# A change to a kernel

A Trainium2 kernel in raw Bass. Each change is traced through the code before it is run; then its result is given, and at the end why.

## The inputs

From the reference program:

~~~python
D_MODEL = 1024
BATCH = 1
SEQ = 256
DEPTH = 2
CTX_LEN = 256
GRID_W = 64
N_MIXERS = 2
N_LAYERS_A = (DEPTH + 1) // 2
N_LAYERS_B = DEPTH // 2
BRANCH_WIDTH = D_MODEL
DA_HEAD_DIM = 64
DA_HEADS = BRANCH_WIDTH // (2 * DA_HEAD_DIM)
DA_QK_WIDTH = DA_HEADS * 2 * DA_HEAD_DIM
DA_IN_WIDTH = 2 * DA_QK_WIDTH + 2 * BRANCH_WIDTH
GQ_HEAD_DIM = 128
GQ_HEADS = BRANCH_WIDTH // GQ_HEAD_DIM
GQ_KV_HEADS = 2
GQ_Q_WIDTH = GQ_HEADS * GQ_HEAD_DIM
GQ_KV_WIDTH = GQ_KV_HEADS * GQ_HEAD_DIM
GQ_IN_WIDTH = GQ_Q_WIDTH + 2 * GQ_KV_WIDTH + BRANCH_WIDTH
ROPE_THETA = 10000.0
Q_BLOCK = 128
NORM_EPS = 1e-6
DEPTH_2 = 1
CHUNK = 64
HEAD_DIM = 64
MIX_WIDTH = D_MODEL
A_WIDTH = MIX_WIDTH // 2
B_WIDTH = MIX_WIDTH - A_WIDTH
A_HEADS = A_WIDTH // HEAD_DIM
B_HEADS = B_WIDTH // HEAD_DIM
KV_LATENT = 128
IDX_HEADS = 4
IDX_DIM = 32
TOPK_MAX = 256
NUM_BUCKETS = 32
MAX_DISTANCE = 128
ROPE_BASE = 10000.0
RMS_EPS = 1e-6
GN_EPS = 1e-5
IN_WIDTH = sum(IN_SIZES)
_drawn_inputs = setup_inputs
def setup_inputs(seed=0):
    out = dict(first_inputs(seed))
    for name, value in second_inputs(seed + 1).items():
        if name != "x":
            out[name + "_2"] = value
    return out
def setup_inputs(seed=0):
    import zlib
    import numpy as np
    out = dict(_drawn_inputs(seed))
    spreads = {}
    factors = {'b_qk_g': 3.729,
     'q_norm_w_2': 8.0,
     'k_norm_w_2': 8.0,
     'kv_norm_w_2': 8.0,
     'rel_bias_2': 14.674,
     'ret_gn_w_2': 103.063,
     'ret_gn_b_2': 93.225,
     'norm2_w_2': 13.773}
    for name, (base, spread) in spreads.items():
        noise = np.random.default_rng([zlib.crc32(name.encode()), seed]).standard_normal(out[name].shape)
        drawn = base * np.exp(spread * noise) if base else spread * noise
        out[name] = __import__('jax').numpy.asarray(drawn.astype(out[name].dtype))
    for name, factor in factors.items():
        out[name] = (out[name] * factor).astype(out[name].dtype)
    return out
~~~

## The kernel

This version passes the check below. Parts that the changes do not touch are left out, as marked.

~~~python
import math
from contextlib import ExitStack
import concourse.bass as bass
from concourse import mybir
F32 = mybir.dt.float32
F32R = mybir.dt.float32r
ALU = mybir.AluOpType
ACTF = mybir.ActivationFunctionType
AX_X = mybir.AxisListType.X
P = 128
D = 1024
KT = D // P
XT = 2
NT = 4
COLS = 512
HALF_KT = 4
RING = 3
HEADS = 8
# ... lines 19 to 26 left out
INADMISSIBLE = -3.0e38
C_SILU, C_PRE, C_N1, C_N2, C_ADAB, C_KV, N_COLS = 0, 16, 32, 40, 48, 96, 97
class Sequence:
    def __init__(self, moved):
        self.moved, self.count, self.last = moved, {}, None
    def note(self, ins, sem):
        self.count[sem.name] = self.count.get(sem.name, 0) + 1
        self.last = (sem, self.count[sem.name])
    def freed(self, ins, name):
        self.last = self.moved(name)
# ... lines 37 to 59 left out
def banks_plan():
    order = {b: [] for b in range(8)}
    place = {}
    def put(name, bank):
        place[name] = (bank, len(order[bank]))
        order[bank].append(name)
# ... lines 66 to 96 left out
    put(("mod1",), 6)
    put(("gate1", 0, 0), 7)
    put(("gate1", 0, 1), 6)
    for c in range(2):
        for s in range(2):
            put(("gate0", s, c), 6 + s)
# ... lines 103 to 106 left out
    for c in range(3):
        for t in gemm_tiles("in1", c):
            put(("turn1", c, t), 2 + t)
    for p in range(XT * HEADS):
        put(("s1", p), 2 + p % 2)
        put(("t1", p), 6)
        put(("pv1", p), 7)
# ... lines 114 to 117 left out
    units("in2", range(6))
    for t in range(XT):
        put(("turn_c", t), 4 + t)
    for t in range(XT):
        for i in range(4):
            put(("idx", t, i), 2 + i)
    for t in range(XT):
        put(("latent", t), 6 + t)
        put(("turn_qa", t), 2 + t)
    put(("bias",), 5)
    for t in range(XT):
# ... lines 129 to 141 stand in the diff
    units("out2", range(2))
    norm("norm3")
    for t in range(XT):
        for c in range(2):
            put(("down", t, c), 2 * t + c)
    for j in range(FFN_STEPS):
        for t in range(XT):
            put(("gu", j, t), 4 + t)
            put(("turn_h", j, t), 6 + t)
    return place
def block_kernel(nc, a, out):
    halves = halves_plan()
    half_no = {key: g for g, key in enumerate(halves)}
    place = banks_plan()
    ctx = ExitStack()
    with ctx:
        def sb(name, shape, dt=F32):
            return ctx.enter_context(nc.sbuf_tensor(name, shape, dt))
        def sem(name):
            return ctx.enter_context(nc.semaphore(name))
        xs = sb("xs", [P, NT, D])
# ... lines 163 to 175 left out
        sc = sb("sc", [P, 8, COLS])
# ... lines 177 to 196 left out
        ss = sb("ss", [P, 256])
# ... lines 198 to 208 left out
        qaT = q_flat[:, 0:1024].rearrange("p (b n) -> p b n", b=4)
        qbT = q_flat[:, 1024:2048].rearrange("p (b n) -> p b n", b=4)
        kbT = q_flat[:, 2048:3072].rearrange("p (b n) -> p b n", b=4)
        kaT = q_flat[:, 3072:3328]
# ... lines 213 to 215 left out
        biasm = kT[:].rearrange("p h n -> p (h n)").rearrange("p (h t k) -> p t h k", h=HEADS, t=XT)
# ... lines 217 to 226 left out
        score = gate0[:, 1, 0:COLS].rearrange("p (t k) -> p t k", t=XT)
        taken = gate0[:, 1, COLS:D].rearrange("p (t k) -> p t k", t=XT)
# ... lines 229 to 237 left out
        psum = ctx.enter_context(nc.psum_tensor("psum", [P, 8, COLS], F32))
        toep_dram = nc.dram_tensor("toep_scratch", (HEADS, COLS), F32, kind="Internal").ap()
        landed = [sem(f"raw_landed{i}") for i in range(RING)]
        s_whi, s_wlo, s_wused = sem("w_hi_ready"), sem("w_lo_ready"), sem("w_first_half_used")
        full = [sem(f"bank{b}_full") for b in range(8)]
        free = [sem(f"bank{b}_free") for b in range(8)]
        s_v, s_a, s_g = sem("vector_seq"), sem("scalar_seq"), sem("pool_seq")
        s_cin, s_xin, s_par, s_par1, s_par2 = sem("consts_in"), sem("x_in"), sem("params_in"), sem("ada1_params_in"), sem("block2_in")
        s_cst = sem("cstat_ready")
        s_mod = sem("mod_rows_ready")
        s_silu = sem("silu_exp")
        s_silu_v = sem("silu_cols")
        s_xn, s_h, s_act = sem("xn_ready"), sem("act_hi_ready"), sem("act_ready")
        s_rot, s_attn = sem("rot_ready"), sem("attn_in_ready")
        s_mx, s_ex, s_comb, s_pt = sem("max_ready"), sem("exp_ready"), sem("probs_ready"), sem("probsT_ready")
        s_tanh, s_sq = sem("tanh_ready"), sem("square_sum_ready")
        s_powin, s_powout = sem("mean_ready"), sem("rstd_ready")
        s_tok = sem("gated_ready")
        s_rinv = sem("rinv_ready")
        s_lamin, s_lamout = sem("lambda_sums"), sem("lambda_exps")
        s_toep, s_toepw, s_toepr, s_idx = sem("toep_ready"), sem("toep_written"), sem("toep_read"), sem("idx_relu_ready")
        s_store = sem("stored")
        s_outr = sem("out_ready")
# ... lines 261 to 266 stand in the diff
        N_CIN = 8
        N_PAR, N_LATE = 3, 10
        mrow1 = act_lo_f32[:, 0:3 * D]
        mrow0g = gate0[:, 0, :]
        k_flat = kT[:].rearrange("p h n -> p (h n)")
        ss_norm = {("norm0", t): t for t in range(NT)}
        ss_norm.update({("norm1", t): 4 + t for t in range(NT)})
        ss_norm.update({("norm2", t): 8 + t for t in range(XT)})
        ss_norm.update({("norm3", t): 10 + t for t in range(XT)})
        ss_post = {("out0", t): 12 + 2 * t for t in range(NT)}
        ss_post.update({("out1", t): 20 + 2 * t for t in range(XT)})
        ss_lat, ss_ka = 24, 26
        def half_src(stage, c, h):
            rows = slice(h * HALF_KT * P, (h + 1) * HALF_KT * P)
            def cut(w, lo, n):
                return w[rows, lo:lo + n].rearrange("(k p) n -> p k n", p=P)
# ... lines 283 to 294 left out
            if stage == "out2":
                return [cut(a["w_out_2"][0], c * COLS, COLS)]
            if stage == "gu":
# ... lines 298 to 317 left out
                key = (stage, c, 1) if stage == "gu" else (stage, c, gemm_tiles(stage, c)[-1])
# ... lines 319 to 352 left out
        def bank(name, n=COLS):
# ... lines 354 to 405 left out
        def bank_full(name):
            return full[place[name][0]]
        def bank_free(name):
            return free[place[name][0]]
        def finished(name):
            b, n = place[name]
            return full[b], n + 1
        def moved(name):
            b, n = place[name]
            return free[b], n + 1
        def tile_cols(t, n=1):
            return slice(t * P, (t + n) * P)
# ... lines 418 to 448 left out
        def _(pe):
            def begin(name):
                b, n = place[name]
                if n:
                    pe.wait_ge(free[b], n)
                return psum[:, b, :]
# ... lines 455 to 466 left out
            def gemm_unit(stage, c, t, parts=(0, 1)):
# ... lines 468 to 471 left out
                for h in parts:
                    pe.wait_ge(s_wlo, g0 + h + 1)
                    hi, lo = w_view(w_hi, g0 + h), w_view(w_lo, g0 + h)
                    for kk in range(HALF_KT):
# ... lines 476 to 480 left out
                        mm = pe.matmul(o[:, 0:n], x_lo, hi[:, kk, :], start=False, stop=(k == KT - 1))
                    if h == 0 and t == (gemm_tiles(stage, c)[-1] if stage != "gu" else XT - 1):
# ... lines 483 to 485 left out
            def ada_half(stage, c, h):
# ... lines 487 to 491 left out
                for kk in range(HALF_KT):
                    k = h * HALF_KT + kk
                    pe.matmul(o, cstat[:, k, :], hi[:, kk, :], start=(k == 0), stop=False)
                    mm = pe.matmul(o, cstat[:, k, :], lo[:, kk, :], start=False, stop=(k == KT - 1))
# ... lines 496 to 499 left out
            def mod_columns(l):
                rows = mrow if l == 0 else mrow1
# ... lines 502 to 504 left out
                for blk in range(2 * KT):
                    mm = pe.matmul(o[:, 2 * blk:2 * blk + 2], rows[:, blk * P:(blk + 1) * P], sel[:, :, 0],
                                   start=True, stop=True)
                mm.then_inc(bank_full((f"mod{l}",)), 1)
            def gate_row(l, s, c):
                rows = mrow1[:, 2 * D:3 * D] if l else mrow0g
# ... lines 511 to 515 left out
            def norm(stage):
                for t in range(norm_tiles[stage]):
                    pe.wait_ge(s_xn, xn_base[stage] + t + 1)
                for k in range(KT):
                    o = begin((stage, k))
                    for t in range(norm_tiles[stage]):
                        mm = pe.transpose(o[:, tile_cols(t)], xn[:, t, k * P:(k + 1) * P], ident[:])
                    mm.then_inc(bank_full((stage, k)), 1)
            def to_feature(stage, tiles, src):
                for t in (range(tiles) if isinstance(tiles, int) else tiles):
                    pe.wait_ge(s_tok, tok_base[stage] + t + 1)
                    for h in range(2):
                        o = begin((stage, t, h))
                        for i in range(HALF_KT):
                            k = h * HALF_KT + i
                            mm = pe.transpose(o[:, tile_cols(i)], src[:, t, k * P:(k + 1) * P], ident[:])
                        mm.then_inc(bank_full((stage, t, h)), 1)
            def turn(name, blocks=4):
                pe.wait_ge(s_rot, rot_no[name] + 1)
                o = begin(name)
                for i in range(blocks):
                    mm = pe.transpose(o[:, tile_cols(i)], rot_buf(name)[:, tile_cols(i)], ident[:])
                mm.then_inc(bank_full(name), 1)
            def turn_probs(name, src, blocks):
                o = begin(name)
                for i in range(blocks):
                    mm = pe.transpose(o[:, tile_cols(i)], src[:, tile_cols(i)], ident[:])
# ... lines 543 to 562 left out
            def scores0(p):
# ... lines 564 to 566 left out
                for s in range(2):
                    rows = slice(64 * s, 64 * s + 64)
                    o = begin(("s0", p, s))
                    pe.matmul(o[:, 0:n], qT[rows, h, tile_cols(t)], kT[rows, h, keys], start=True, stop=True).then_inc(bank_full(("s0", p, s)), 1)
            def values0(p):
# ... lines 572 to 576 left out
                for i in range(blocks):
                    mm = pe.matmul(o[:, 0:P], probs[:, tile_cols(i)], vbuf[:, NT - blocks + i, tile_cols(h)],
# ... lines 579 to 617 left out
            for c, t in units:
                pe.wait_ge(*moved(("turn1", c, t)))
            def scores1(p):
                t, h = divmod(p, HEADS)
                o = begin(("s1", p))
                pe.matmul(o, qT[:, h, tile_cols(t)], kT[:, h // 4, :], start=True, stop=True).then_inc(bank_full(("s1", p)), 1)
            def values1(p):
                t, h = divmod(p, HEADS)
                pe.wait_ge(*moved(("t1", p)))
                o = begin(("pv1", p))
                probs = sc[:, 6 + p % 2, :]
                for i in range(NT):
                    mm = pe.matmul(o[:, 0:P], probs[:, tile_cols(i)], vbuf[:, i, tile_cols(h // 4)],
                                   start=(i == 0), stop=(i == NT - 1))
                mm.then_inc(bank_full(("pv1", p)), 1)
# ... lines 633 to 635 left out
            for p in range(XT * HEADS):
                pe.wait_ge(*moved(("s1", p)))
# ... lines 638 to 653 left out
            for t in range(XT):
                pe.wait_ge(*moved(("in2", 0, t)))
                o = begin(("turn_c", t))
                for i, src in enumerate((lat, iq, ik4)):
                    mm = pe.transpose(o[:, tile_cols(i)], src[:, t, :], ident[:])
                mm.then_inc(bank_full(("turn_c", t)), 1)
            gemm_unit("in2", 1, 1)
            for t in range(XT):
                pe.wait_ge(*moved(("turn_c", t)))
            for t in range(XT):
                for i in range(4):
                    rows = slice(32 * i, 32 * i + 32)
                    o = begin(("idx", t, i))
                    pe.matmul(o[:, 0:256], iqT[rows, tile_cols(t)], ikT[rows, :], start=True, stop=True).then_inc(bank_full(("idx", t, i)), 1)
            pe.wait_ge(s_late, 16 * N_LATE)
            for t in range(XT):
                o = begin(("latent", t))
                pe.matmul(o[:, 0:P], cT[:, tile_cols(t)], w_ukv[:].rearrange("p a d -> p (a d)"),
                              start=True, stop=True).then_inc(bank_full(("latent", t)), 1)
# ... lines 673 to 676 left out
            pe.wait_ge(s_par2, 16 * 4)
            o = begin(("bias",))
            pe.matmul(o[0:HEADS, :], relb[:], onehot, start=True, stop=True).then_inc(bank_full(("bias",)), 1)
# ... lines 680 to 684 left out
            for t in range(XT):
                turn(("turn_kb", t))
                pe.wait_ge(s_ka, t + 1)
                o = begin(("turn_ka", t))
                pe.transpose(o[:, 0:P], ka2[:, t, :], ident[:]).then_inc(bank_full(("turn_ka", t)), 1)
            gemm_unit("in2", 4, 1)
            in2(5)
            for t in range(XT):
                pe.wait_ge(*moved(("turn_qb", t)))
                pe.wait_ge(*moved(("turn_kb", t)))
                pe.wait_ge(*moved(("in2", 4, t)))
            def ret_scores(h):
                rows = slice(64 * (h % 2), 64 * (h % 2) + 64)
                o = begin(("ret_s", h))
# ... lines 699 to 709 stand in the diff
                mm = pe.matmul(y_out[0][:, d], m[:, 0:P], vb[:, 0, d], start=True, stop=True)
                if h == HEADS - 1:
                    mm.then_inc(bank_full(("ret_y", 0)), 1)
                pe.matmul(y_out[1][:, d], m[:, P:256], vb[:, 0, d], start=True, stop=False)
                mm = pe.matmul(y_out[1][:, d], m[:, 256:384], vb[:, 1, d], start=False, stop=True)
                if h == HEADS - 1:
                    mm.then_inc(bank_full(("ret_y", 1)), 1)
                else:
                    mm.then_inc(s_yret, 1)
            def scores2(p):
                t, hp = divmod(p, 4)
                for e in range(2):
# ... lines 722 to 733 stand in the diff
                for e in range(2):
                    for i in range(2):
                        mm = pe.matmul(o[:, 64 * e:64 * e + 64], probs[:, tile_cols(2 * e + i)], va[:, i, :],
                                       start=(i == 0), stop=(i == 1))
                mm.then_inc(bank_full(("pv2", p)), 1)
            to_feature("turn_o2", XT, mix)
            for c in range(2):
                for t in range(XT):
                    gemm_unit("out2", c, t)
            norm("norm3")
            down_out = {(t, c): begin(("down", t, c)) for t in range(XT) for c in range(2)}
            def turn_hidden(j):
                for t in range(XT):
                    pe.wait_ge(*moved(("gu", j, t)))
                    o = begin(("turn_h", j, t))
                    for i in range(2):
                        mm = pe.transpose(o[:, tile_cols(i)], sc[:, 4 + 2 * (j % 2) + t, tile_cols(i)], ident[:])
                    mm.then_inc(bank_full(("turn_h", j, t)), 1)
            def down(j):
                g = half_no[("down", j, 0)]
                pe.wait_ge(s_wlo, g + 1)
                hi, lo = w_view(w_hi, g), w_view(w_lo, g)
                for t in range(XT):
                    pe.wait_ge(*moved(("turn_h", j, t)))
                    for i in range(2):
                        k = 2 * (j % 2) + i
                        x_hi, x_lo = act_hi[:, k, tile_cols(XT + t)], act_lo[:, k, tile_cols(XT + t)]
                        for c in range(2):
# ... lines 762 to 766 left out
                            mm = pe.matmul(o, x_lo, hi[:, i, w], start=False, stop=last)
                            if last:
                                mm.then_inc(bank_full(("down", t, c)), 1)
                if not last:
                    mm.then_inc(s_wused, 1)
# ... lines 772 to 781 left out
        def _(act):
            seq = Sequence(moved)
            done_halves = [0]
            def split_through(g):
                while done_halves[0] <= min(g, len(halves) - 1):
                    n = done_halves[0]
                    act.wait_ge(landed[n % RING], landed_at[n])
                    if n >= RING:
                        act.wait_ge(*released[n - RING])
                    seq.note(act.activation(w_hi[:, n % RING, 0:half_size(n)], raw[:, n % RING, 0:half_size(n)],
                                             ACTF.Copy).then_inc(s_whi, 1), s_whi)
                    done_halves[0] += 1
            def run_chunk(stage, c, unit, before_norm=False):
                g0 = half_no[(stage, c, 0)]
                tiles = gemm_tiles(stage, c)
                for t in tiles:
                    if t == tiles[-1] and not before_norm:
                        split_through(g0 + 3)
                    unit(c, t)
                if not before_norm:
                    split_through(g0 + 4)
            def square_sum(name, src, dst_junk, accum=None):
                act.wait_ge(*seq.last)
                if accum is None:
                    ins = act.activation(dst_junk, src, ACTF.Square)
                else:
                    ins = act.activation(dst_junk, src, ACTF.Square, accum_out=accum)
                assert seq.count.get(s_sq.name, 0) == sq_no[name], name
                seq.note(ins.then_inc(s_sq, 1), s_sq)
            def norm_modulated(stage, l):
                for k in range(KT + 2):
# ... lines 813 to 821 left out
                    if k >= 2:
                        act.wait_ge(*moved((stage, k - 2)))
# ... lines 824 to 983 left out
            def exp1(p):
# ... lines 985 to 988 left out
                seq.freed(act.activation(sc[:, p % 2, :], psum[:, b, :], ACTF.Exp, bias=nmax[:, p % 2, 0:1],
                                             accum_out=rsum[:, p % 2, 0:1]).then_inc(bank_free(("s1", p)), 1), ("s1", p))
# ... lines 991 to 1014 left out
            def unit2(c, t):
                name = ("in2", c, t)
                ps = psum[:, place[name][0], :]
                if c == 0:
                    act.wait_ge(*finished(name))
                    seq.note(act.activation(iq[:, t, :], ps[:, 128:256], ACTF.Copy).then_inc(s_a, 1), s_a)
                    seq.note(act.activation(ik4[:, t, :].rearrange("p (r d) -> p r d", r=4),
                                             ps[:, 256:288].unsqueeze(1).broadcast_to((P, 4, 32)), ACTF.Copy).then_inc(s_a, 1), s_a)
                    seq.note(act.activation(iw[:, t, :], ps[:, 288:292], ACTF.Copy, scale=0.5).then_inc(s_a, 1), s_a)
                    square_sum(("lat", t), ps[:, 0:P], vecs[:], ss[:, ss_lat + t:ss_lat + t + 1])
                elif c == 1:
                    act.wait_ge(*finished(name))
                    square_sum(("qa", t), ps, sc[:, 5 + t, :])
                    if t == 0:
                        for u in range(XT):
# ... lines 1030 to 1032 left out
                            seq.note(act.activation(cT[:, tile_cols(u)], tp[:, 0:P], ACTF.Copy,
                                                     scale=cols[:, C_KV:C_KV + 1]).then_inc(s_a, 1), s_a)
                            seq.note(act.activation(iqT[:, tile_cols(u)], tp[:, P:2 * P], ACTF.Copy).then_inc(s_a, 1), s_a)
                            seq.freed(act.activation(ikT[:, tile_cols(u)], tp[:, 2 * P:3 * P], ACTF.Copy).then_inc(bank_free(nm), 1), nm)
                    else:
                        for u in range(XT):
                            for i in range(4):
                                nm = ("idx", u, i)
                                act.wait_ge(*finished(nm))
                                seq.freed(act.activation(relus[:, u, i, :], psum[:, place[nm][0], 0:256], ACTF.Relu,
                                                         scale=32.0 ** -0.5).then_inc(bank_free(nm), 1), nm)
                elif c == 2:
                    nm = ("latent", t)
                    act.wait_ge(*finished(nm))
                    square_sum(("ka", t), psum[:, place[nm][0], 0:64], vecs[:, 0:64], ss[:, ss_ka + t:ss_ka + t + 1])
                    if t == 1:
                        for u in range(XT):
                            move(qaT[:, :, tile_cols(u)], ("turn_qa", u), scale=0.125)
                elif c == 3:
                    if t == 1:
                        for u in range(XT):
                            move(qbT[:, :, tile_cols(u)], ("turn_qb", u))
                elif c == 4:
                    move(vb[:, t, :], name)
                    if t == 0:
                        for u in range(XT):
                            move(kbT[:, :, tile_cols(u)], ("turn_kb", u), scale=0.125)
                            move(kaT[:, tile_cols(u)], ("turn_ka", u), n=P)
                else:
# ... lines 1062 to 1070 stand in the diff
                    v = sc[:, p % 2, 256 * e:256 * e + 256]
# ... lines 1072 to 1087 stand in the diff
                if j:
                    act.wait_ge(*moved(("gu", j - 1, t)))
                seq.note(act.activation(sc[:, t, 0:256], psum[:, 4 + t, 0:256], ACTF.Tanh, scale=0.5).then_inc(s_tanh, 1), s_tanh)
            def hidden_hi(j):
                for t in range(XT):
                    act.wait_ge(*finished(("turn_h", j, t)))
                    if j >= 2:
                        act.wait_ge(*released[half_no[("down", j - 2, 0)]])
                    ps = psum[:, 6 + t, 0:256].rearrange("p (k n) -> p k n", k=2)
                    k = 2 * (j % 2)
                    seq.note(act.activation(act_hi[:, k:k + 2, tile_cols(XT + t)], ps, ACTF.Copy).then_inc(s_h, 1), s_h)
            for j in range(FFN_STEPS):
# ... lines 1100 to 1102 left out
                split_through(half_no.get(("gu", j + 1, 0), 0))
                gate_tanh(j, 1)
                split_through(half_no.get(("gu", j + 1, 1), 0))
                split_through(half_no[("down", j, 0)])
            hidden_hi(FFN_STEPS - 1)
        @block.gpsimd
        def _(pool):
            seq = Sequence(moved)
# ... lines 1111 to 1117 left out
            def powers_through(key):
                while n_pows[0] <= pow_at[key][0]:
                    n, w = pows[n_pows[0]]
                    pool.wait_ge(s_powin, n_pows[0] + 1)
                    seq.note(pool.tensor_tensor(rstd[:, n:n + w], ms[:, n:n + w], half_neg[:, 0:w], ALU.pow).then_inc(s_powout, 1), s_powout)
                    n_pows[0] += 1
            powers_through(("norm0", NT - 1))
# ... lines 1125 to 1135 left out
            for t in range(NT):
                pool.wait_ge(*moved(("in0", 6, t)))
                pool.wait_ge(*moved(("in0", 7, t)))
                z = zbuf[:, t, :].rearrange("p (h d) -> p h d", d=P)
                seq.note(pool.tensor_tensor(z, z, subln[:].unsqueeze(1).broadcast_to((P, HEADS, P)), ALU.mult).then_inc(s_zg, 1), s_zg)
            for t in range(NT):
                powers_through(("sub", t))
                n = pow_at[("sub", t)][1]
                o = qT[:, :, tile_cols(t)]
                pool.wait_ge(*seq.last)
                seq.note(pool.tensor_tensor(o, o, rstd[:, n:n + HEADS].unsqueeze(2).broadcast_to((P, HEADS, P)), ALU.mult).then_inc(s_og, 1), s_og)
                if t < NT - 1:
# ... lines 1148 to 1153 stand in the diff
            seq = Sequence(moved)
            done_halves = [0]
            def split_through(g):
                while done_halves[0] <= min(g, len(halves) - 1):
                    n = done_halves[0]
                    r = slice(0, half_size(n))
                    dve.wait_ge(s_whi, n + 1)
                    seq.note(dve.tensor_tensor(w_lo[:, n % RING, r], raw[:, n % RING, r],
                                                w_hi[:, n % RING, r].bitcast(F32), ALU.subtract).then_inc(s_wlo, 1), s_wlo)
                    done_halves[0] += 1
            def run_chunk(stage, c, unit, before_norm=False):
                g0 = half_no[(stage, c, 0)]
                tiles = gemm_tiles(stage, c)
                for t in tiles:
                    if t == tiles[-1] and not before_norm:
                        split_through(g0 + 3)
                    unit(c, t)
                if not before_norm:
                    split_through(g0 + 4)
            def free_bank(name):
                dve.wait_ge(*seq.last)
                seq.freed(dve.tensor_copy(ss[0:1, 255:256], psum[0:1, place[name][0], 0:1]).then_inc(bank_free(name), 1), name)
            def mean_power(key, sums, width, scale, eps=EPS):
                i, n, w = pow_at[key]
                assert i == seq.count.get(s_powin.name, 0) and w == width, key
                seq.note(dve.tensor_scalar(ms[:, n:n + w], sums, scale, eps, ALU.mult, ALU.add).then_inc(s_powin, 1), s_powin)
# ... lines 1180 to 1185 left out
            def norm_in(stage):
                tiles = norm_tiles[stage]
                for t in range(tiles):
                    squares((stage, t))
                    n0 = ss_norm[(stage, t)]
                    mean_power((stage, t), ss[:, n0:n0 + 1], 1, 1.0 / D)
                for t in range(tiles):
                    assert seq.count.get(s_xn.name, 0) == xn_base[stage] + t
                    seq.note(dve.tensor_scalar(xn[:, t, :], xs[:, t, :], rs((stage, t)), None, ALU.mult).then_inc(s_xn, 1), s_xn)
            def norm_lo_modulated(stage, l):
                for k in range(KT + 2):
                    if k < KT:
                        dve.wait_ge(s_modx, act_base[stage] + k + 1)
                        r = slice(XT * P, NT * P)
                        seq.freed(dve.tensor_scalar(sc[:, 4 + k % 4, r], psum[:, place[(stage, k)][0], r], mod[:, l, 0, k, 1:2],
                                                    mod[:, l, 1, k, 1:2], ALU.mult, ALU.add).then_inc(bank_free((stage, k)), 1), (stage, k))
# ... lines 1202 to 1205 left out
            def norm_lo(stage):
                c0, r = NORM_COLS[stage], slice(0, XT * P)
                for k in range(KT):
                    dve.wait_ge(s_h, h_base[stage] + k + 1)
                    seq.freed(dve.scalar_tensor_tensor(out=act_lo[:, k, r], in0=psum[:, place[(stage, k)][0], r],
                                                       scalar=cols[:, c0 + k:c0 + k + 1], in1=act_hi[:, k, r].bitcast(F32),
                                                       op0=ALU.mult, op1=ALU.subtract).then_inc(bank_free((stage, k)), 1), (stage, k))
            def to_feature(stage, tiles):
                dve.wait_ge(*finished(last_unit(before_act[stage])))
                for t in (range(tiles) if isinstance(tiles, int) else tiles):
                    for h in range(2):
# ... lines 1217 to 1220 left out
                        seq.freed(dve.tensor_tensor(act_lo[:, r, tile_cols(t)], ps,
                                                        act_hi[:, r, tile_cols(t)].bitcast(F32), ALU.subtract).then_inc(bank_free(name), 1), name)
            def rope(src, table, heads, half, dst, src_name=None, on_done=None):
# ... lines 1224 to 1232 left out
                ins = dve.tensor_tensor(tb[:, :, 1, :], x[:, :, 0, :], one_sin, ALU.mult)
                if src_name:
                    seq.freed(ins.then_inc(bank_free(src_name), 1), src_name)
# ... lines 1236 to 1239 left out
                seq.note(dve.tensor_tensor(o[:, :, 1, :], ta[:, :, 1, :], tb[:, :, 1, :], ALU.add).then_inc(s_rot, 1), s_rot)
# ... lines 1241 to 1246 left out
            seq.note(dve.scalar_tensor_tensor(out=silu_t[:, 1, :], in0=silu_t[:, 1, :], scalar=1.0,
                                               in1=silu_t[:, 0, :], op0=ALU.add, op1=ALU.mult).then_inc(s_v, 1), s_v)
# ... lines 1249 to 1251 left out
            seq.freed(dve.tensor_copy(cols[:, 0:N_COLS], psum[:, place[("cols",)][0], 0:N_COLS]).then_inc(bank_free(("cols",)), 1), ("cols",))
# ... lines 1253 to 1268 left out
            def mod_sums(l):
# ... lines 1270 to 1273 left out
                for w in range(2):
                    ins = dve.tensor_tensor(mod[:, l, 1 - w], ps[:, w], b[:, w].unsqueeze(2).broadcast_to((P, KT, 2)), ALU.add)
# ... lines 1276 to 1401 left out
            def norm_mean(stage, t):
                squares((stage, t))
                n0 = ss_norm[(stage, t)]
                mean_power((stage, t), ss[:, n0:n0 + 1], 1, 1.0 / D)
            def normed(stage, t):
                seq.note(dve.tensor_scalar(xn[:, t, :], xs[:, t, :], rs((stage, t)), None, ALU.mult).then_inc(s_xn, 1), s_xn)
# ... lines 1408 to 1431 left out
            def unit1(c, t):
# ... lines 1433 to 1444 left out
                r, buf = rs(key), sc[:, 7, :] if t < XT else rot_buf(nm)
                for h in range(w):
                    ins = dve.scalar_tensor_tensor(out=buf[:, tile_cols(h)], in0=psum[:, place[name][0], tile_cols(h)],
# ... lines 1448 to 1490 left out
            for t in range(XT):
                z = zbuf[:, t, :].rearrange("p (h d) -> p h d", d=P)
                seq.note(dve.scalar_tensor_tensor(out=z, in0=qT[:, :, tile_cols(t)], scalar=0.5, in1=z,
                                                   op0=ALU.mult, op1=ALU.mult).then_inc(s_tok, 1), s_tok)
# ... lines 1495 to 1503 left out
            def unit2(c, t):
                name = ("in2", c, t)
                ps = psum[:, place[name][0], :]
                if c == 0:
                    squares(("lat", t))
                    mean_power(("lat", t), ss[:, ss_lat + t:ss_lat + t + 1], 1, 1.0 / P)
                    seq.freed(dve.tensor_scalar(lat[:, t, :], ps[:, 0:P], rs(("lat", t)), None, ALU.mult).then_inc(bank_free(name), 1), name)
                elif c == 1:
                    squares(("qa", t))
                    n0 = 120 + 8 * t
                    seq.note(dve.tensor_reduce(ss[:, n0:n0 + 8], sc[:, 5 + t, :].rearrange("p (h d) -> p h d", d=64),
                                                AX_X, ALU.add).then_inc(s_v, 1), s_v)
                    dve.wait_ge(*seq.last)
                    mean_power(("qa", t), ss[:, n0:n0 + 8], 8, 1.0 / 64)
                    buf = sc[:, 7, :].rearrange("p (h d) -> p h d", d=64)
                    v = ps.rearrange("p (h d) -> p h d", d=64)
                    dve.wait_ge(*seq.last)
                    seq.freed(dve.tensor_tensor(buf, v, rs(("qa", t)).unsqueeze(2).broadcast_to((P, 8, 64)), ALU.mult).then_inc(bank_free(name), 1), name)
# ... lines 1522 to 1524 left out
                    seq.note(dve.tensor_tensor(rot_buf(nm).rearrange("p (h d) -> p h d", d=64), buf,
                                                qkn2[:, 0, :].unsqueeze(1).broadcast_to((P, 8, 64)), ALU.mult).then_inc(s_rot, 1), s_rot)
# ... lines 1527 to 1558 left out
            def keys2(t):
                squares(("ka", t))
                nm = ("latent", t)
                lp = psum[:, place[nm][0], :]
                mean_power(("ka", t), ss[:, ss_ka + t:ss_ka + t + 1], 1, 1.0 / 64)
                dve.wait_ge(*finished(("turn_c", XT - 1)))
                seq.note(dve.tensor_copy(va[:, t, :], lp[:, 64:128]).then_inc(s_v, 1), s_v)
                r = rs(("ka", t))
# ... lines 1567 to 1571 left out
            def index_scores(t):
                acc = score[:, t, :]
                for i in range(4):
                    dve.wait_ge(*moved(("idx", t, i)))
                    r = relus[:, t, i, :]
                    if i:
                        dve.wait_ge(*seq.last)
                        seq.note(dve.scalar_tensor_tensor(out=acc, in0=r, scalar=iw[:, t, i:i + 1], in1=acc,
                                                           op0=ALU.mult, op1=ALU.add).then_inc(s_v, 1), s_v)
                    else:
                        seq.note(dve.tensor_scalar(acc, r, iw[:, t, 0:1], None, ALU.mult).then_inc(s_v, 1), s_v)
                dve.wait_ge(*seq.last)
                for half in range(2):
                    limit = t * P + 64 * (half + 1)
                    if limit < 256:
                        seq.note(dve.memset(score[64 * half:64 * half + 64, t, limit:256], INADMISSIBLE).then_inc(s_v, 1), s_v)
            def top(t, first, last):
                acc = score[:, t, :]
                for _ in range(first, last):
                    dve.wait_ge(*seq.last)
                    seq.note(dve.max(best, acc).then_inc(s_v, 1), s_v)
                    dve.wait_ge(*seq.last)
# ... lines 1594 to 1605 stand in the diff
                    dve.wait_ge(s_yret, h - 1)
                ps = psum[:, place[nm][0], :]
# ... lines 1608 to 1614 stand in the diff
                yc = sc[:, 4 + t, :].rearrange("p (h d) -> p h d", d=64)
                n0 = 140 + 16 * t
                seq.note(dve.tensor_reduce(ss[:, n0:n0 + 8], y, AX_X, ALU.add).then_inc(s_v, 1), s_v)
                dve.wait_ge(*seq.last)
                seq.note(dve.tensor_scalar(ss[:, n0:n0 + 8], ss[:, n0:n0 + 8], 1.0 / 64, None, ALU.mult).then_inc(s_v, 1), s_v)
# ... lines 1620 to 1641 stand in the diff
                t, hp = divmod(p, 4)
                dve.wait_ge(s_ex, p + 1)
                seq.note(dve.reciprocal(rinv[:, p % 2, 0:2], rsum[:, p % 2, :]).then_inc(s_v, 1), s_v)
                dve.wait_ge(*seq.last)
                dve.wait_ge(*finished(("pv2", p)))
# ... lines 1647 to 1653 stand in the diff
                    seq.freed(ins.then_inc(bank_free(("pv2", p)), 1), ("pv2", p))
            def group_mean(t):
                squares(("gn", t))
                n0 = 140 + 16 * t + 8
                seq.note(dve.tensor_reduce(ss[:, n0:n0 + 8], sc[:, 6 + t, :].rearrange("p (h d) -> p h d", d=64), AX_X, ALU.add).then_inc(s_v, 1), s_v)
                dve.wait_ge(*seq.last)
                mean_power(("gn", t), ss[:, n0:n0 + 8], 8, 1.0 / 64, GN_EPS)
            def group_norm(t):
                yc = sc[:, 4 + t, :].rearrange("p (h d) -> p h d", d=64)
                flat = sc[:, 4 + t, :]
                seq.note(dve.tensor_tensor(yc, yc, rs(("gn", t)).unsqueeze(2).broadcast_to((P, 8, 64)), ALU.mult).then_inc(s_v, 1), s_v)
                dve.wait_ge(*seq.last)
                seq.note(dve.tensor_tensor(flat, flat, gn_wb[:, 0, :], ALU.mult).then_inc(s_v, 1), s_v)
# ... lines 1667 to 1693 stand in the diff
                n_tanh[0] += 1
                th, hid = sc[:, t, 0:256], sc[:, 4 + 2 * (j % 2) + t, 0:256]
                seq.note(dve.scalar_tensor_tensor(out=sc[:, 2 + t, 0:256], in0=th, scalar=1.0, in1=psum[:, 4 + t, 0:256],
                                                   op0=ALU.add, op1=ALU.mult).then_inc(s_v, 1), s_v)
                dve.wait_ge(*seq.last)
                if j >= 2:
                    dve.wait_ge(*finished(("turn_h", j - 2, t)))
                seq.freed(dve.scalar_tensor_tensor(out=hid, in0=sc[:, 2 + t, 0:256], scalar=0.5,
                                                       in1=psum[:, 4 + t, 256:512], op0=ALU.mult, op1=ALU.mult).then_inc(bank_free(nm), 1), nm)
            def hidden_lo(j):
                for t in range(XT):
# ... lines 1705 to 1707 left out
                    hi = act_hi[:, k:k + 2, tile_cols(XT + t)].bitcast(F32)
                    seq.freed(dve.tensor_tensor(act_lo[:, k:k + 2, tile_cols(XT + t)], ps, hi, ALU.subtract).then_inc(bank_free(("turn_h", j, t)), 1), ("turn_h", j, t))
            for j in range(FFN_STEPS):
# ... lines 1711 to 1713 left out
                split_through(half_no.get(("gu", j + 1, 0), 0))
                gate_up(j, 1)
                split_through(half_no.get(("gu", j + 1, 1), 0))
                split_through(half_no[("down", j, 0)])
            hidden_lo(FFN_STEPS - 1)
            for t in range(XT):
                for c in range(2):
                    nm = ("down", t, c)
                    dve.wait_ge(*finished(nm))
                    v = xs[:, t, c * COLS:(c + 1) * COLS]
                    seq.note(dve.tensor_tensor(v, v, psum[:, place[nm][0], :], ALU.add).then_inc(s_outr, 1), s_outr)
def _constants():
# ... lines 1726 to 1734 left out
    rows, cols = tok // 64, tok % 64
# ... lines 1736 to 1760 left out
def kernel(**inputs):
# ... lines 1762 to 1770 left out
    for key, v in arrays.items():
        args[key[3:]] = nc.dram_tensor(key, v.shape, mybir.dt.from_np(v.dtype), kind="ExternalInput").ap()
# ... lines 1773 to 1776 left out
~~~

## The check

Each version is built for the chip and then run in the instruction-level simulator with its race detector on. The run must end, and the outputs must be finite and agree with the reference within bounds. A version can fail by a data race, a semaphore race, a deadlock, NaN or inf, wrong values, a read of memory that it has not written, or a refusal by the build. The simulator fills memory that was never written with NaN and refuses most reads of bytes that still belong to an earlier tile. The race detector takes semaphore waits and drains, with what follows from them, as order. Queue order serves between TensorE's matmuls and transposes, except in the row-tile case below; on another engine it does not order a compute instruction's write after an earlier compute instruction's read, whatever the distance. It also counts as data races, when nothing orders them, two engines on one PSUM bank and 32-partition quadrant, reads included; two matmuls from different row tiles of one tiling mode into one bank and quadrant; and two Pool instructions in which different Q7 cores both read or both write the same 16 partitions, the cores being counted from each operand's start partition. A wait on an engine's compute instruction covers its earlier compute instructions. Most reads of SBUF or PSUM bytes last written under another tensor's name are refused, padding included.

## Change 1, to the kernel above

~~~diff
--- before.py
+++ after.py
@@ -129,13 +129,13 @@
         put(("turn_ka", t), 6 + t)
         put(("turn_qb", t), 2 + t)
         put(("turn_kb", t), 4 + t)
+    for t in range(XT):
+        put(("ret_y", t), t)
     for h in range(HEADS):
-        put(("ret_s", h), 2 + h % 2)
-    for t in range(XT):
-        put(("ret_y", t), 6 + t)
+        put(("ret_s", h), 4 + h % 2)
     for p in range(8):
-        put(("s2", p, 0), 2 + 2 * (p % 2))
-        put(("s2", p, 1), 3 + 2 * (p % 2))
+        put(("s2", p, 0), 2)
+        put(("s2", p, 1), 3)
         put(("t2", p), 6)
         put(("pv2", p), 7)
     to_feature("turn_o2", XT)
@@ -261,6 +261,7 @@
         s_yc = sem("centred")
         s_half = sem("minus_half")
         s_modx, s_psq = sem("x_modulated"), sem("product_square_sum_ready")
+        s_mark, s_masked = sem("taken_ready"), sem("bias_masked")
         s_late, s_sub, s_ka = sem("late_params_in"), sem("subln_scaled"), sem("keys_normed")
         s_zg, s_og = sem("gate_branch_weighted"), sem("head_outputs_normed")
         s_res, s_yret = sem("residual_ready"), sem("retention_head_done")
@@ -699,11 +700,7 @@
                 pe.matmul(o[:, 0:256], kbT[rows, h // 2, 0:P], qbT[rows, h // 2, 0:256], start=True, stop=True)
                 pe.matmul(o[:, 256:384], kbT[rows, h // 2, P:256], qbT[rows, h // 2, P:256],
                               start=True, stop=True).then_inc(bank_full(("ret_s", h)), 1)
-            y_out = [begin(("ret_y", t)) for t in range(XT)]
-            ret_scores(0)
-            for h in range(HEADS):
-                if h + 1 < HEADS:
-                    ret_scores(h + 1)
+            def ret_values(h):
                 pe.wait_ge(*moved(("ret_s", h)))
                 m = sc[:, 4 + h % 2, :]
                 d = slice(64 * h, 64 * h + 64)
@@ -722,12 +719,20 @@
                     rows = slice(64 * e, 64 * e + 64)
                     o = begin(("s2", p, e))
                     pe.matmul(o[:, 0:256], qaT[rows, hp, tile_cols(t)], kaT[rows, :], start=True, stop=True).then_inc(bank_full(("s2", p, e)), 1)
+            y_out = [begin(("ret_y", t)) for t in range(XT)]
             scores2(0)
+            ret_scores(0)
+            ret_scores(1)
             for p in range(8):
                 if p + 1 < 8:
                     scores2(p + 1)
                 pe.wait_ge(s_ex, p + 1)
                 turn_probs(("t2", p), sc[:, p % 2, :], 4)
+                for h in (2 * p, 2 * p + 1):
+                    if h < HEADS:
+                        ret_values(h)
+                    if h + 2 < HEADS:
+                        ret_scores(h + 2)
                 pe.wait_ge(*moved(("t2", p)))
                 o = begin(("pv2", p))
                 probs = sc[:, 2 + p % 2, :]
@@ -1062,9 +1067,6 @@
                     tanh_half(gb[:, t, :], name)
             for c in range(6):
                 run_chunk("in2", c, unit2)
-            for t in range(XT):
-                act.wait_ge(s_yc, t + 1)
-                square_sum(("gn", t), sc[:, 4 + t, :], sc[:, 6 + t, :])
             for p in range(8):
                 act.wait_ge(s_mx, (NT + XT) * HEADS + p + 1)
                 for e in range(2):
@@ -1072,16 +1074,24 @@
                     seq.note(act.activation(v, v, ACTF.Exp, bias=nmax[:, p % 2, e:e + 1],
                                              accum_out=rsum[:, p % 2, e:e + 1]).then_inc(s_ex if e else s_a, 1), s_ex if e else s_a)
                 move(sc[:, 2 + p % 2, :], ("t2", p), wait_for=("pv2", p - 2) if p >= 2 else None)
+                if p == 4:
+                    for t in range(XT):
+                        act.wait_ge(s_yc, t + 1)
+                        square_sum(("gn", t), sc[:, 4 + t, :], sc[:, 6 + t, :])
             to_feature("turn_o2", XT)
-            for c in range(2):
-                run_chunk("out2", c, lambda c, t: None)
-            for t in range(XT):
-                act.wait_ge(*moved(("out2", 0, t)))
-                act.wait_ge(*moved(("out2", 1, t)))
-                square_sum(("norm3", t), xs[:, t, :],
-                           sc[:, 2 * (t % 2):2 * (t % 2) + 2, :].rearrange("p a n -> p (a n)"),
-                           ss[:, ss_norm[("norm3", t)]:ss_norm[("norm3", t)] + 1])
+            def unit_out2(c, t):
+                if c == 1:
+                    act.wait_ge(*moved(("out2", 0, t)))
+                    act.wait_ge(*moved(("out2", 1, t)))
+                    square_sum(("norm3", t), xs[:, t, :],
+                               sc[:, 2 * (t % 2):2 * (t % 2) + 2, :].rearrange("p a n -> p (a n)"),
+                               ss[:, ss_norm[("norm3", t)]:ss_norm[("norm3", t)] + 1])
+            run_chunk("out2", 0, unit_out2)
+            unit_out2(1, 0)
+            split_through(half_no[("gu", 0, 1)])
+            unit_out2(1, 1)
             norm("norm3")
+            split_through(half_no[("gu", 0, 1)] + 1)
             n_tanh = [0]
             def gate_tanh(j, t):
                 act.wait_ge(*finished(("gu", j, t)))
@@ -1148,6 +1158,12 @@
                     z = zbuf[:, t, :].rearrange("p (h d) -> p h d", d=P)
                     pool.wait_ge(*seq.last)
                     seq.note(pool.tensor_tensor(z, o, z, ALU.mult).then_inc(s_tok, 1), s_tok)
+            powers_through(("ka", XT - 1))
+            pool.wait_ge(s_toepr, 32)
+            for t in range(XT):
+                pool.wait_ge(s_mark, t + 1)
+                seq.note(pool.tensor_tensor(biasm[:, t], biasm[:, t], taken[:, t, :].unsqueeze(1).broadcast_to((P, HEADS, 256)),
+                                            ALU.add).then_inc(s_masked, 1), s_masked)
             powers_through(("norm3", XT - 1))
         @block.vector
         def _(dve):
@@ -1594,12 +1610,11 @@
                     seq.note(dve.match_replace(acc, best, acc, LOWEST).then_inc(s_v, 1), s_v)
             def mark(t):
                 dve.wait_ge(*seq.last)
-                seq.note(dve.tensor_scalar(taken[:, t, :], score[:, t, :], -3.2e38, INADMISSIBLE,
-                                            ALU.is_gt, ALU.mult).then_inc(s_v, 1), s_v)
+                seq.note(dve.tensor_scalar(taken[:, t, :], score[:, t, ::-1], -3.2e38, INADMISSIBLE,
+                                            ALU.is_gt, ALU.mult).then_inc(s_mark, 1), s_mark)
             for c in range(6):
                 run_chunk("in2", c, unit2)
-            dve.wait_ge(s_par2, 16 * 4)
-            for h in range(HEADS):
+            def decayed(h):
                 nm = ("ret_s", h)
                 dve.wait_ge(*finished(nm))
                 if h >= 2:
@@ -1608,7 +1623,7 @@
                 m = sc[:, 4 + h % 2, :]
                 seq.note(dve.tensor_tensor(m[:, 0:256], ps[:, 0:256], decay[:, h, :], ALU.mult).then_inc(s_v, 1), s_v)
                 seq.freed(dve.tensor_tensor(m[:, 256:384], ps[:, 256:384], decay[:, h, 0:P], ALU.mult).then_inc(bank_free(nm), 1), nm)
-            for t in range(XT):
+            def centred(t):
                 nm = ("ret_y", t)
                 dve.wait_ge(*finished(("ret_y", 1)))
                 y = psum[:, place[nm][0], :].rearrange("p (h d) -> p h d", d=64)
@@ -1620,22 +1635,20 @@
                 dve.wait_ge(*seq.last)
                 seq.note(dve.tensor_tensor(yc, y, ss[:, n0:n0 + 8].unsqueeze(2).broadcast_to((P, 8, 64)), ALU.subtract).then_inc(s_yc, 1), s_yc)
                 free_bank(nm)
-            dve.wait_ge(s_toepr, 32)
+            dve.wait_ge(s_par2, 16 * 4)
             def max2(p):
                 t, hp = divmod(p, 4)
                 buf = sc[:, p % 2, :]
                 if p >= 2:
                     dve.wait_ge(*finished(("t2", p - 2)))
+                if hp == 0:
+                    dve.wait_ge(s_masked, t + 1)
+                v = buf.rearrange("p (e k) -> p e k", e=2)
                 for e in range(2):
                     nm = ("s2", p, e)
                     dve.wait_ge(*finished(nm))
-                    rev = biasm[:, t, 2 * hp + e, ::-1]
-                    seq.freed(dve.tensor_tensor(buf[:, 256 * e:256 * e + 256], psum[:, place[nm][0], 0:256], rev,
-                                                    ALU.add).then_inc(bank_free(nm), 1), nm)
-                dve.wait_ge(*seq.last)
-                v = buf.rearrange("p (e k) -> p e k", e=2)
-                seq.note(dve.tensor_tensor(v, v, taken[:, t, :].unsqueeze(1).broadcast_to((P, 2, 256)),
-                                            ALU.add).then_inc(s_v, 1), s_v)
+                    seq.freed(dve.tensor_tensor(buf[:, 256 * e:256 * e + 256], psum[:, place[nm][0], 0:256],
+                                                biasm[:, t, 2 * hp + e, ::-1], ALU.add).then_inc(bank_free(nm), 1), nm)
                 dve.wait_ge(*seq.last)
                 seq.note(dve.tensor_reduce(nmax[:, p % 2, :], v, AX_X, ALU.max, negate=True).then_inc(s_mx, 1), s_mx)
             def out2(p):
@@ -1647,7 +1660,7 @@
                 ps = psum[:, 7, 0:P].rearrange("p (e d) -> p e d", e=2)
                 dst = mix[:, t, hp * P:(hp + 1) * P].rearrange("p (e d) -> p e d", e=2)
                 ins = dve.tensor_tensor(dst, ps, rinv[:, p % 2, 0:2].unsqueeze(2).broadcast_to((P, 2, 64)), ALU.mult)
-                if hp == 3:
+                if p == 7:
                     seq.note(ins.then_inc(s_tok, 1), s_tok)
                     free_bank(("pv2", p))
                 else:
@@ -1667,27 +1680,41 @@
                 dve.wait_ge(*seq.last)
                 seq.note(dve.tensor_tensor(flat, flat, gn_wb[:, 1, :], ALU.add).then_inc(s_v, 1), s_v)
                 dve.wait_ge(*seq.last)
+                done = s_v if t else s_tok
                 seq.note(dve.scalar_tensor_tensor(out=mix[:, t, 512:1024], in0=flat, scalar=0.5, in1=gb[:, t, :],
-                                                   op0=ALU.mult, op1=ALU.mult).then_inc(s_v, 1), s_v)
+                                                   op0=ALU.mult, op1=ALU.mult).then_inc(done, 1), done)
             max2(0)
             for p in range(8):
                 if p + 1 < 8:
                     max2(p + 1)
-                if p < XT:
-                    group_mean(p)
-                elif p < 2 * XT:
-                    group_norm(p - XT)
+                for h in (2 * p, 2 * p + 1):
+                    if h < HEADS:
+                        decayed(h)
+                if p == 5:
+                    group_mean(0)
+                    group_mean(1)
+                elif p > 5:
+                    group_norm(p - 6)
                 out2(p)
+                if p == 3:
+                    centred(0)
+                    centred(1)
             to_feature("turn_o2", XT)
             def add_out(c, t):
                 nm = ("out2", c, t)
                 dve.wait_ge(*finished(nm))
                 v = xs[:, t, c * COLS:(c + 1) * COLS]
                 seq.freed(dve.tensor_tensor(v, v, psum[:, place[nm][0], :], ALU.add).then_inc(bank_free(nm), 1), nm)
-            for c in range(2):
-                run_chunk("out2", c, add_out)
-            norm_in("norm3")
+            run_chunk("out2", 0, add_out)
+            add_out(1, 0)
+            norm_mean("norm3", 0)
+            add_out(1, 1)
+            normed("norm3", 0)
+            norm_mean("norm3", 1)
+            normed("norm3", 1)
+            split_through(half_no[("gu", 0, 1)])
             norm_lo("norm3")
+            split_through(half_no[("gu", 0, 1)] + 1)
             def gate_up(j, t):
                 nm = ("gu", j, t)
                 dve.wait_ge(s_tanh, n_tanh[0] + 1)
~~~

### Trace

1. The hunks, in order.
 - Plan: `ret_y` goes to banks 0 and 1, `ret_s` to 4 and 5, `s2` to 2 and 3 for every p; `t2` stays in 6 and `pv2` in 7.
 - Semaphores: `s_mark` and `s_masked` are new.
 - PE: retention becomes `ret_values(h)`, interleaved into the p loop.
 - ACT: the `gn` square sums move to p == 4; the `out2` and `norm3` sequence is rewritten.
 - Pool: after the `ka` powers, `taken` is added into `biasm` in place.
 - DVE: `mark` reads reversed `score`; `decayed`, `centred`, `max2`, `group_mean`, `group_norm` are rescheduled; `s_tok` moves; `norm3` is pipelined.

2. Bank plan against issue order. Bank 2 gets `turn_qb` 0, then `s2(0..7,0)`; bank 4 gets `turn_kb` 0, then `ret_s` 0, 2, 4, 6; bank 6 gets `turn_ka` 0, then `t2`. PE issues each bank's names in that order, and `pe.wait_ge(free[b], n)` guards each reuse. Banks of the `in2`, `out2` and `turn_o2` units are left out; their puts stay before or after this block as their instructions do.

3. Row tiles. `ret_s` uses rows `64 * (h % 2)`, so bank 4 sees only rows 0-63 and bank 5 only rows 64-127. `s2(p, e)` uses rows 64·e: bank 2 the low tile, bank 3 the high tile. No two row tiles share a bank without a free wait between them.

4. Does `scores2(0)` now read `qaT` or `kaT` too early? ACT in c == 4, t == 0 issues vb0, kb0, ka0, kb1, ka1; vb1 follows at t == 1. PE waits `moved(("in2", 4, t))` for t = 1, which is later than ka1 and the c == 2 qaT moves. Both operands are complete.

5. First trip. PE issues s2(0), ret_s 0, ret_s 1. DVE max2(0) frees banks 2 and 3; PE issues s2(1), waits `s_ex` 1, turns t2(0), then waits for ret_s 0. DVE runs max2(1), for which s2(1) is already issued, then decayed(0) and decayed(1). PE runs ret_values(0), ret_s 2, ret_values(1), ret_s 3, then pv2(0) after ACT moves t2(0). DVE out2(0) follows. No cycle.

6. Middle trips. At p = 1, max2(2) needs s2(2) and t2(0); both precede. decayed(2) needs ret_s 2 and `s_yret` ≥ 1, that is, head 0 done; decayed(3) needs 2, that is, heads 0 and 1. These protect `sc[4 + h % 2]` before rewriting. At p = 3, ret_values(6) and (7) finish `ret_y`; decayed(7) needs 6, heads 0..5. PE then reaches pv2(3), DVE out2(3), then centred(0), centred(1).

7. Does `centred` overwrite `sc[4]` or `sc[5]` under PE? It waits `finished(("ret_y", 1))`, whose increment is head 7's last matmul, so all m reads are over. The accumulating pair of y_out[1] is consecutive in its bank, so a later head's `start=True` cannot land between the two. By the Trainium skill's PSUM page such a flag clears bits, not data, and finished columns keep their sums.

8. ACT at p == 4 waits `s_yc` 1 and 2. DVE makes them after out2(3), which needs pv2(3) and ACT's t2(3) move, both earlier in ACT's queue. DVE group_mean at p = 5 waits for the square sums; ACT issues them before exp of p = 5. max2(6), ahead of group_mean, needs t2(4) and s2(6). s2(6) is issued at PE's p = 5 after max2(5). No cycle here either. group_norm(0) and (1) at p = 6 and 7 rewrite `sc[4 + t]` after ACT's reads, since the square sum was awaited by group_mean.

9. Mask arithmetic. Does the reversal agree? `taken[k]` now holds the mark of score[255−k]; Pool adds it to stored bias[k]; max2 reads with `::-1`, so position j receives bias[255−j] plus mark of score[j]. That equals the old bias[255−j] + taken_old[j]. For selected keys the added value is 0, and for others −3e38 dominates; the finite sum does not overflow at these sizes. Shapes are `[P, 8, 256]` on both sides.

10. Mask ordering. Pool waits `s_toepr` 32 before touching the DMA-written `biasm`, and `s_mark` t+1 before reading `taken`. max2 waits `s_masked` t+1 at p = 0 and p = 4; the removed DVE wait on toepr is implied. Could Pool block a power DVE needs earlier? The printed unit order makes lat, qa, ka; `powers_through(("ka", XT - 1))` runs them first, and the gn powers come only after max2(0) has passed. The calls of `mark` are left out. Operands are SBUF only, so Pool may read them.

11. The removed `wait_ge(*seq.last)` in max2 stood before an in-place add that has gone. The remaining wait precedes `tensor_reduce` and covers both halves of `buf`. The next write of `buf` at p+2 waits for t2(p), which follows exp and the reduce.

12. `s_tok`. Old: out2(3) and out2(7). New: group_norm(0) at p = 6, when out2(0..3) have run and mix tile 0 is complete; then out2(7), with group_norm(1) before it. Two increments still. For p = 3 the else branch frees pv2 once; p = 7 uses `free_bank`.

13. The `out2` tail. Let g0 be out2's first half; two halves per column chunk put gu(0,0) at g0+4 and gu(0,1) at g0+5. Both engines split through g0+4 in chunk 0. ACT then waits moved(1,0), squares tile 0, splits g0+5 (which needs release of g0+2 by PE's unit (1,1)), and squares tile 1. DVE add_out(1,0), norm_mean 0, add_out(1,1), normed 0 never wait for something ACT does later. Weight g0+5 needs raw slot g0+2, already split by DVE.

14. DVE's `split_through(g0+5)` precedes norm_lo, and ACT has already made that hi half; both split g0+6 after the norm, with g0+3 released before PE's norm3 transposes. The junk squares write `sc` 0..3, whose PE readers ended before pv2(7), which precedes `out2`. normed(0) reads xs tile 0 after ACT's awaited square sum, so DVE's own adds are complete. Order of `sq_no` and powers stays gn 0, gn 1, norm3 0, norm3 1.

15. Weighing. No fault was followed to failure. The riskiest new access is Pool's in-place write of `biasm`, closed by `pool.wait_ge(s_toepr, 32)` before it and `dve.wait_ge(s_masked, t + 1)` after it. What remains is the left-out bank placements and `mark` calls. The forecast is a pass.

Verdict before the run: it passes the check (chance of passing: 86 in 100).

### Result

The version passed the check.

## Why change 1 passed

A near version failed with a data race:

~~~text
PsumBankConflict: PSUM bank conflict (core 0): PE WRITE(psum) and the earlier PE WRITE(psum) both use PSUM bank 2, partitions 0-31, and nothing orders them: the earlier instruction is PE instruction #2523 and engine PE is only synchronized with PE instructions through #2522. PSUM collision: two Tensor Engine matmuls from different row tiles (stationary operands at SBUF partitions 0 and 64, tiling mode 64x128) write the same PSUM bank quadrant (partitions 0-127 and 0-127) without ordering. The PE array runs different row tiles of one tiling mode concurrently; on trn2 this is NRT error 1004 (PSUM_COLLISION) at 4 or more fp32 columns per matmul and silently wrong sums at 1-2 columns.
[cut]
~~~

From that version to this one:

~~~diff
--- before.py
+++ after.py
@@ -135,5 +135,6 @@
         put(("ret_s", h), 4 + h % 2)
     for p in range(8):
-        put(("s2", p), 2 + p % 2)
+        put(("s2", p, 0), 2)
+        put(("s2", p, 1), 3)
         put(("t2", p), 6)
         put(("pv2", p), 7)
@@ -715,9 +716,8 @@
             def scores2(p):
                 t, hp = divmod(p, 4)
-                o = begin(("s2", p))
                 for e in range(2):
                     rows = slice(64 * e, 64 * e + 64)
-                    mm = pe.matmul(o[:, 256 * e:256 * e + 256], qaT[rows, hp, tile_cols(t)], kaT[rows, :], start=True, stop=True)
-                mm.then_inc(bank_full(("s2", p)), 1)
+                    o = begin(("s2", p, e))
+                    pe.matmul(o[:, 0:256], qaT[rows, hp, tile_cols(t)], kaT[rows, :], start=True, stop=True).then_inc(bank_full(("s2", p, e)), 1)
             y_out = [begin(("ret_y", t)) for t in range(XT)]
             scores2(0)
@@ -1642,11 +1642,12 @@
                 if p >= 2:
                     dve.wait_ge(*finished(("t2", p - 2)))
-                nm = ("s2", p)
-                dve.wait_ge(*finished(nm))
                 if hp == 0:
                     dve.wait_ge(s_masked, t + 1)
                 v = buf.rearrange("p (e k) -> p e k", e=2)
-                seq.freed(dve.tensor_tensor(v, psum[:, place[nm][0], :].rearrange("p (e k) -> p e k", e=2),
-                                            biasm[:, t, 2 * hp:2 * hp + 2, ::-1], ALU.add).then_inc(bank_free(nm), 1), nm)
+                for e in range(2):
+                    nm = ("s2", p, e)
+                    dve.wait_ge(*finished(nm))
+                    seq.freed(dve.tensor_tensor(buf[:, 256 * e:256 * e + 256], psum[:, place[nm][0], 0:256],
+                                                biasm[:, t, 2 * hp + e, ::-1], ALU.add).then_inc(bank_free(nm), 1), nm)
                 dve.wait_ge(*seq.last)
                 seq.note(dve.tensor_reduce(nmax[:, p % 2, :], v, AX_X, ALU.max, negate=True).then_inc(s_mx, 1), s_mx)
~~~

The tightest place is `scores2`. Its two matmuls use `rows = slice(64 * e, 64 * e + 64)`, so their stationary operands lie in different row tiles, and no wait makes the second follow the first: the wait in `begin` between them is only for the earlier use of the second's bank. Safety comes from `put(("s2", p, 0), 2)` and `put(("s2", p, 1), 3)`: each row tile has its own bank. When a bank is used again for the next p, `begin` waits on `free[b]`, which `max2` raises after reading.

The near version placed both halves at `2 + p % 2`, in columns 0:256 and 256:512 of one bank. Its message reports PE writes to bank 2 from row tiles at SBUF partitions 0 and 64, unordered; the pair is likely the two matmuls of one `s2(p)` with even p, since the message does not name them.

The deciding rule is in the check (queue order does not serve across row tiles), in the message, and on the Trainium skill's PSUM page: different row tiles may not write one bank at the same time. Disjoint columns do not help.

The retention scores follow the same pattern: `4 + h % 2` matches `64 * (h % 2)`, so each of banks 4 and 5 holds one row tile's scores.

The trace in hindsight. Step 3 decided it: it matches e to bank 2 or 3 and closes exactly the fault of the near version.

Step 8 is false in "both earlier in ACT's queue": pv2(3) is PE work, and only the t2(3) move, on which it waits, is in ACT's queue. Its conclusion stands, since neither needs anything ACT does after that move.

Step 14 is false in "whose PE readers ended before pv2(7)": `probs = sc[:, 2 + p % 2, :]` makes pv2(7) itself a reader of `sc` 3. The access is still ordered, since `out2(7)` waits `finished(("pv2", p))` and the `turn_o2` and `out2` work follows it.

Steps 13 and 14 rest on left-out `halves_plan`, `released` and `sq_no`; step 9 rests on the unprinted value of `LOWEST`, and step 10 on left-out `mark` calls and power order. The pass settles these doubts for this simulator run only; the chip was not run.

To carry over. When a change repacks PSUM banks for matmuls of one tiling mode whose operands start at different row tiles, check that each tile keeps its own bank or quadrant, or that a wait or an explicit drain separates the writes; disjoint columns do not suffice.
